# A change to a kernel

A Trainium2 kernel in raw Bass. Each change is traced through the code before it is run; then its result is given, and at the end why.

## The inputs

From the reference program:

~~~python
D_MODEL = 1024
BATCH = 1
SEQ = 256
DEPTH = 2
DEC_BATCH = 8
DEC_SEQ = 1
PAST_LEN = 2048
PAGE_SIZE = 128
A_HEADS = 6
A_NOPE = 64
A_ROPE = 32
A_VDIM = 64
Q_LORA = 256
KV_LORA = 128
ATTN_QBLOCK = 128
B_HEADS = 6
B_HDIM = 64
DIL_PATTERNS = ((128, 1), (512, 4), (2048, 16))
B_MAX_WINDOW = 2048
C_CH = 256
C_WIDTH = 31
A_WIDTH = A_HEADS * A_VDIM
B_WIDTH = B_HEADS * B_HDIM
MIX_WIDTH = A_WIDTH + B_WIDTH + C_CH
IN_COLS = Q_LORA + KV_LORA + A_ROPE + 3 * B_WIDTH + 2 * C_CH
PEER_HEADS = 8
N_KEYS = 128
N_EXPERTS = N_KEYS * N_KEYS
PEER_KDIM = 256
PEER_TOPK = 16
PEER_BLOCK = 128
ROPE_THETA = 10000.0
EPS = 1e-6
NEG_INF = -1e30
kernel_name = "hymba_mla_dilated_conformer_peer_step"
~~~

The reference program's inputs, by name, type and shape:

~~~text
x_prompt: float32 [1, 256, 1024]
x_sample: float32 [8, 1, 1024]
cache_kv_latent: float32 [2, 160, 128, 128]
cache_k_rope: float32 [2, 160, 128, 32]
state_win_k: float32 [2, 8, 2048, 6, 64]
state_win_v: float32 [2, 8, 2048, 6, 64]
state_conv: float32 [2, 8, 30, 256]
page_table: int32 [8, 16]
norm_mix: float32 [2, 1024]
w_in: float32 [2, 1024, 2080]
q_norm: float32 [2, 256]
w_uq: float32 [2, 256, 576]
kv_norm: float32 [2, 128]
w_ukv: float32 [2, 128, 768]
conv_w: float32 [2, 31, 256]
conv_b: float32 [2, 256]
conv_ln_g: float32 [2, 256]
conv_ln_b: float32 [2, 256]
w_out: float32 [2, 1024, 1024]
norm_ffn: float32 [2, 1024]
peer_wq: float32 [2, 1024, 2048]
peer_subkeys: float32 [2, 8, 2, 128, 128]
peer_u: float32 [2, 16384, 1024]
peer_v: float32 [2, 16384, 1024]
norm_final: float32 [1024]
~~~

## The kernel

This version passes the check below. Parts that the changes do not touch are left out, as marked.

~~~python
from contextlib import ExitStack
import numpy as np
import concourse.bass as bass
from concourse import mybir
F32 = mybir.dt.float32
F32R = mybir.dt.float32r
I32 = mybir.dt.int32
U32 = mybir.dt.uint32
ALU = mybir.AluOpType
ACT = mybir.ActivationFunctionType
AX = mybir.AxisListType.X
P = 128
D = 1024
KD = D // P
SEQ, NB = 256, 8
T = SEQ + NB
TOK = [(0, 128), (128, 128), (256, 8)]
DEPTH = 2
PAST, PAGE = 2048, 128
# ... lines 20 to 22 left out
NOPE, ROPE, LAT = 64, 32, 128
HD = 64
# ... lines 25 to 31 left out
PH, NK, TOPK = 8, 128, 16
NSUB = 2 * PH
EPS = 1e-6
# ... lines 35 to 40 stand in the diff
EXP_TILE = (24, 52, 34)
SLOT_TILE = {0: 31, 1: 60}
PT_TILE, PR_TILE = 42, 44
# ... lines 44 to 50 stand in the diff
XO = ((0, 1, 2), (2, 0, 1))
def job_plan():
    jobs = [(("hT", k), "VA"[k % 2]) for k in range(KD)]
    jobs += [(("z", c, t), "A") for c in range(5) for t in range(3)]
    jobs += [(("cqT", 0), "A"), (("cqT", 1), "A"), (("ckvT",), "A"), (("krT",), "A"), (("ukT",), "A")]
    jobs += [(("q", t, n), "A") for t in range(3) for n in range(2)]
    jobs += [(("qbT", g), "V") for g in range(HP)] + [(("kbT", g), "V") for g in range(HP)]
    jobs += [(("qnT", g), "A") for g in range(HP)] + [(("qrT", g), "A") for g in range(2)] + [(("qrS",), "A")]
# ... lines 59 to 107 left out
NUM = {name: n for n, (name, _) in enumerate(JOBS)}
# ... lines 109 to 111 left out
READ = {}
for _n, (_name, _who) in enumerate(JOBS):
    READ[_name] = (_who, sum(w == _who for _, w in JOBS[:_n + 1]))
def program(nc, A, C, outs):
    (y_p, y_s, lat_p, kr_p, wk_p, wv_p, cv_p, lat_s, kr_s, wk_s, wv_s, cv_s) = outs
    with ExitStack() as ctx:
        def sb(name, shape, dt=F32):
            return ctx.enter_context(nc.sbuf_tensor(name, shape, dt))
        layer_sems = []
        def sem(name):
            s = ctx.enter_context(nc.semaphore(name))
            layer_sems.append(s)
            return s
        now = [0]
        def pair(name):
            return [ctx.enter_context(nc.semaphore(f"{name}{i}")) for i in range(DEPTH)]
# ... lines 128 to 134 stand in the diff
        stat = sb("stat", [P, 16])
        bnst = sb("bnst", [P, 3, 8])
        nmx = sb("nmx", [P, 2 * NH, 2])
        den = sb("den", [P, 2 * NH, 2])
        rden = sb("rden", [P, 2 * NH, 2])
        hsel = sb("hsel", [P, 33])
        pages = sb("pages", [P, NB], I32)
# ... lines 142 to 154 left out
        rounded = {}
        with ExitStack() as view:
            for a, n in ((0, 4096), (4096, 7296), (11392, 4096), (15488, 896), (16384, 4096), (20480, 4096), (24576, 4096), (28672, 4096)):
                rounded[a] = view.enter_context(nc.sbuf_tensor(f"big_r{a}", [P, n], F32R))
        big = sb("big", [P, BIG + TAIL])
        O_HT, O_HP, O_SLOT = 8192, 8192 + KD * T, 8192 + KD * T + KD * T + 2048
        with nc.sbuf_tensor("region", [P, O_SLOT + 3 * T], F32) as region:
            pass
# ... lines 163 to 186 stand in the diff
        at = [0]
        def cut(n):
# ... lines 189 to 300 left out
        phot = cut(256)[0:64].rearrange("p (a b) -> p a b", a=TOPK)
        assert at[0] <= BIG
# ... lines 303 to 309 stand in the diff
        moved_a = pair("moved_by_scalar")
        gm_ld = pair("mixer_gain_loaded")
        small_ld = sem("small_loads")
        w_ld = [[ctx.enter_context(nc.semaphore(f"weights_{n}{i}")) for n in ("even", "odd")] for i in range(DEPTH)]
        w_first = [[ctx.enter_context(nc.semaphore(f"first_weights{n}_{i}")) for n in range(2)] for i in range(DEPTH)]
# ... lines 315 to 356 left out
        coef_ready = pair("sample_weights_ready")
# ... lines 358 to 360 left out
        hotC_ready = sem("onehot_b_by_scalar")
        g_prod = sem("gate_product")
# ... lines 363 to 377 stand in the diff
        gy_used = pair("sample_v_rows_used")
        scp_ready = sem("sample_scores_in_rows")
        tq_ready = sem("sample_tops_in_pairs")
        rsel_set = sem("sample_spread_set")
        hSx_set = pair("sample_tokens_spread")
        gz_ready = pair("sample_inputs_ready")
        gel_ready = pair("sample_gelu_ready")
        copied = pair("window_copied")
        f_gld = ctx.enter_context(nc.semaphore("final_gain_loaded"))
        store = ctx.enter_context(nc.semaphore("store"))
        past_ld = ctx.enter_context(nc.semaphore("past_loaded"))
        pastb_ld = ctx.enter_context(nc.semaphore("past_second_half_loaded"))
        pastr_ld = ctx.enter_context(nc.semaphore("past_second_half_rope_loaded"))
        erow_u_ld = [ctx.enter_context(nc.semaphore(f"u_rows_gathered{b}")) for b in range(NB)]
        erow_v_ld = [ctx.enter_context(nc.semaphore(f"v_rows_gathered{b}")) for b in range(NB)]
        rows_ready = ctx.enter_context(nc.semaphore("past_rows_ready"))
        scp_ld = ctx.enter_context(nc.semaphore("sample_scores_spread"))
# ... lines 395 to 401 stand in the diff
        cleared = ctx.enter_context(nc.semaphore("layer_cleared"))
        begun = ctx.enter_context(nc.semaphore("layer_begun"))
        x0_ready = ctx.enter_context(nc.semaphore("first_columns_final"))
        f_out, f_y = (ctx.enter_context(nc.semaphore(n)) for n in
                                     ("final_stored", "final_y"))
        moved = {"V": moved_v, "A": moved_a}
# ... lines 408 to 412 left out
        def arrive(eng, *name):
            eng.wait_ge(product[now[0]], NUM[name] + 1)
# ... lines 415 to 420 left out
        def L(name, l):
            a = A[name][bass.ds(l, 1)]
            names = " ".join("abcdef"[:len(a.shape) - 1])
            return a.rearrange(f"o {names} -> (o {names.split(' ')[0]}) {' '.join(names.split(' ')[1:])}")
        def O(ap, l):
            a = ap[bass.ds(l, 1)]
            names = "abcdef"[:len(a.shape) - 1]
            return a.rearrange(f"o {' '.join(names)} -> (o {names[0]}) {' '.join(names[1:])}")
        WCH = ([("w_in", c0, n) for c0, n in ZCH] + [("w_out", 512 * c, 512) for c in range(2)]
               + [("peer_wq", 512 * c, 512) for c in range(4)])
        W_LAST = [NUM["z", c, 2] + 1 for c in range(5)] + [NUM["xo", c, XO[c][2]] + 1 for c in range(2)]
# ... lines 432 to 438 left out
        def _(sp):
# ... lines 440 to 452 left out
            for l in range(DEPTH):
                now[0] = l
                def load_w(n):
# ... lines 456 to 460 left out
                    src = L(name, l).rearrange("(k p) c -> p k c", p=P)[:, :, c0:c0 + k]
# ... lines 462 to 466 left out
                def load_gain(m):
                    with nc.allow_non_contiguous_dma(reason="per-channel gains, a few KB"):
                        sp.dma_start(g_mix, L("norm_mix", m).rearrange("(k p) -> p k", p=P)).then_inc(gm_ld[m], 16)
                def load_first(m, i):
                    n, k = i // KD, i % KD
                    name, c0, cols = WCH[n]
                    sp.dma_start(wview(n)[:, k, :], L(name, m)[P * k:P * k + P, c0:c0 + cols]).then_inc(w_first[m][n], 16)
# ... lines 474 to 528 left out
                def load_wq(i):
                    src = L("peer_wq", l).rearrange("(k p) c -> p k c", p=P)[:, :, 512 * i:512 * i + 512]
                    sp.dma_start(wq_raw[i].rearrange("p (k c) -> p k c", k=KD), src).then_inc(wq_ld[i], 16)
                sp.wait_ge(product[now[0]], NUM["ow", 1] + 1)
                load_wq(0)
                sp.wait_ge(product[now[0]], W_LAST[5])
                load_wq(1)
                load_wq(2)
                sp.wait_ge(product[now[0]], W_LAST[6])
                load_wq(3)
# ... lines 539 to 591 stand in the diff
                sp.wait_ge(f_y, i + 1)
                dst = y_p[0, t0:t0 + n, :] if t < 2 else y_s.rearrange("b s d -> (b s) d")
                sp.dma_start(dst, fin[0:n, t, :]).then_inc(f_out, 16)
            sp.wait_ge(f_out, 16 * 3)
        @block.gpsimd
        def _(pool):
            pool.memset(ones[:, :], 1.0)
            pool.memset(stat[:, :], 1.0).then_inc(ones_set, 1)
            for l in range(DEPTH):
# ... lines 601 to 608 left out
                def load_past(b, name, done):
                    row = bass.IndirectOffsetOnAxis(ap=pidx[:, b:b + 1].bitcast(U32), axis=0)
                    dst = past_of[b] if name == "cache_kv_latent" else pastr[:, b % 4]
                    pool.indirect_dma_start(dst.rearrange("p g c -> p (g c)"), None,
                                            A[name].rearrange("l n (s t) c -> (l n s) (t c)", s=8), row).then_inc(done, 16)
# ... lines 614 to 677 left out
        def _(pe):
# ... lines 679 to 683 left out
            def turn(*name, parts):
                o = begin(*name)
                for src, rows, cols, c0 in parts:
                    mm = pe.transpose(o[0:cols, c0:c0 + rows], src, ident[0:rows, 0:rows])
                mm.then_inc(product[now[0]], 1)
            def turn_rows(name, src, first):
                for k in range(KD):
                    begin(name, k)
                for done, rows in ((2, (0, 2)), (3, (1,))):
# ... lines 693 to 698 left out
                    for t in rows:
                        t0, m = TOK[t]
                        for k in range(KD):
                            mm = pe.transpose(bank(name, k)[:, t0:t0 + m], src[0:m, t, 128 * k:128 * k + 128], ident[0:m, 0:m])
# ... lines 703 to 708 left out
            def dense(name, parts, n_out, cols, conv=False, each=None):
                o = begin(*name)
                for i, (lhs, rhs) in enumerate(parts):
# ... lines 712 to 715 left out
                    mm = pe.matmul(o[0:n_out, 0:cols], lhs, rhs, start=(i == 0), stop=(i == len(parts) - 1))
                mm.then_inc(product[now[0]], 1)
            def dense_few(name, parts, n_out, cols):
                o = begin(*name)
                sub = cols // 4
                for i, (lhs, rhs) in enumerate(parts):
                    for g in range(4):
                        mm = pe.matmul(o[32 * g:32 * g + n_out, sub * g:sub * g + sub], lhs, rhs[:, sub * g:sub * g + sub],
                                       start=(i == 0), stop=(i == len(parts) - 1), skip_group_check=True)
                mm.then_inc(product[now[0]], 1)
            def tokens(src, c0, n=128):
# ... lines 727 to 733 stand in the diff
                for c, (c0, n) in enumerate(ZCH):
                    if c < 2:
                        pe.wait_ge(w_first[l][c], 16 * KD)
                    else:
                        pe.wait_ge(w_ld[now[0]][c % 2], 16 * (c // 2))
                    for t, (t0, m) in enumerate(TOK):
                        parts = [(hT[:, k, t0:t0 + m], wview(c)[:, k, :]) for k in range(KD)]
# ... lines 741 to 770 left out
                for h in range(NH):
                    r0 = 64 * (h % 2)
# ... lines 773 to 784 left out
                def scores(u):
                    o = begin("S", u)
                    h = u % NH
                    for i, c0 in ((0, 0), (1, 128)):
                        K = 128 * (i + 1)
                        qs = slice(128 * i, 128 * i + 128)
                        if u < NH:
                            r0 = 32 * (h % 4)
                            pe.matmul(o[:, c0:c0 + K], qlT[:, h, qs], ckvT[:, 0:K], start=True, stop=False)
                            mm = pe.matmul(o[:, c0:c0 + K], qrT[r0:r0 + 32, h // 4, qs], krT[r0:r0 + 32, 0:K], start=False, stop=True)
# ... lines 795 to 915 left out
                for h in range(NH):
                    r0 = 64 * (h % 2)
                    mm = pe.matmul(o[r0:r0 + 64, NB * (h // 2):NB * (h // 2) + NB], wuv[:, HD * h:HD * h + HD], olT[:, :, h],
# ... lines 919 to 940 left out
                for g in range(5):
                    if g < 4:
                        whi, wlo = (w[g].rearrange("p (k c) -> p k c", k=KD) for w in (wq_hi, wq_lo))
                        for i in range(4):
# ... lines 945 to 958 left out
                            for k in range(KD):
                                mm = pe.matmul(o[:, 0:T], wlo[:, k, c], hiT[:, k, :], start=False, stop=(k == KD - 1))
                            mm.then_inc(product[now[0]], 1)
# ... lines 962 to 965 left out
                    if g:
                        wait_moved(pe, "pq", 4 * g - 1)
                        for t in (2, 0, 1):
                            t0, m = TOK[t]
                            o = begin("s", t, g - 1)
                            for i in range(4):
                                n = 4 * g - 4 + i
                                if t == 2:
                                    mm = pe.matmul(o[32 * i:32 * i + 32, 0:128], pqT[:, n, T - 32:T], skT[:, n, :], start=True, stop=True,
                                                   skip_group_check=True)
                                else:
                                    mm = pe.matmul(o[0:m, 128 * i:128 * i + 128], pqT[:, n, t0:t0 + m], skT[:, n, :], start=True, stop=True)
                            mm.then_inc(product[now[0]], 1)
# ... lines 979 to 1021 stand in the diff
                    if j == PR_TILE:
                        wait_moved(pe, "pT")
# ... lines 1024 to 1028 left out
                            slots(t)
                    if j == JH:
                        wait_moved(pe, "slot", 1)
# ... lines 1032 to 1047 stand in the diff
                        pe.wait_ge(gelu_done, NK)
                        pe.wait_ge(g_used, NGRP)
                        pe.wait_ge(hSx_set[now[0]], 1)
                        for half in range(2):
                            o = begin("hB", half)
                            for i in range(4):
                                mm = pe.matmul(o[:, 128 * i:128 * i + 128], hSx[:, 4 * half + i, :, :].rearrange("p b i -> p (b i)"),
                                               ident[:, :], start=True, stop=True)
                            mm.then_inc(product[now[0]], 1)
                    b = (j - GY_TILE) // STEP
                    if 0 <= b < NB and b % 2 and j == GY_TILE + STEP * b:
# ... lines 1059 to 1063 left out
                        for half in range(2):
                            for i in range(2):
                                g = 2 * half + i
                                mm = pe.matmul(o_y[32 * g:32 * g + NB, 0:512], coef[:, b - 1 + i, :], gath[i][:, 512 * half:512 * half + 512],
# ... lines 1068 to 1071 left out
        def _(act):
# ... lines 1073 to 1092 left out
            for l in range(DEPTH):
# ... lines 1094 to 1215 left out
                for t, (t0, m) in enumerate(TOK):
                    o = read("yt", t)
                    act.copy(yt[0:m, t, :], o[0:m, 0:CC]).then_inc(moved_a[now[0]], 1)
# ... lines 1219 to 1222 left out
                def query_high(i, p):
# ... lines 1224 to 1226 left out
                    act.copy(wq_hi[i][:, c], wq_raw[i][:, c]).then_inc(wq_high, 1)
                for p in range(4):
                    query_high(0, p)
                for c in range(2):
                    o = read("xo", c, 2)
                    for g in range(4):
                        e = act.copy(xoS[:, 512 * c + 128 * g:512 * c + 128 * g + 128], o[32 * g:32 * g + NB, 128 * g:128 * g + 128])
# ... lines 1234 to 1236 left out
                for t in (2, 0, 1):
                    root(l, FFN, t)
# ... lines 1239 to 1244 stand in the diff
                    if g < 4:
                        for n in range(4 * g, 4 * g + 4):
                            o = read("pq", n)
                            act.copy(pqT[:, n, :], o[:, 0:T]).then_inc(moved_a[now[0]], 1)
                            if g == 1:
                                query_high(3, n % 4)
                        if g == 0:
                            for i in range(4):
                                o = read("skT", i)
# ... lines 1254 to 1259 stand in the diff
                            o = read("s", t, g - 1)
                            if t == 2:
                                act.copy(sc[:, t, g - 1, :], o[:, 0:128]).then_inc(moved_a[now[0]], 1)
                            else:
                                act.copy(sc[0:m, t, 4 * g - 4:4 * g, :].rearrange("p n c -> p (n c)"), o[0:m, 0:512]).then_inc(moved_a[now[0]], 1)
                def slots(t):
# ... lines 1266 to 1275 stand in the diff
                    for k in range(2):
                        act.activation(hotB[g % 2][:, 2 + k, :], iota[:, :], ACT.Abs, bias=slotT[:, 1, GG * g + 2 + k:GG * g + 3 + k], scale=-1.0).then_inc(dist_ready, 1)
                    for k in range(2):
                        tk = slice(GG * g + 2 + k, GG * g + 3 + k)
# ... lines 1280 to 1310 stand in the diff
                    for t in range(2):
                        if j == EXP_TILE[t]:
                            act.wait_ge(cand_max, (1, 3)[t])
                            act.activation(sel[:, t, 2, :], sel[:, t, 2, :], ACT.Exp).then_inc(gexp, 1)
                    if j == PT_TILE:
                        o = read("pT")
                        act.copy(pselT, o[0:TOPK, 0:3 * 64]).then_inc(moved_a[now[0]], 1)
                    if j in SLOT_TILE.values():
# ... lines 1319 to 1321 left out
                        act.copy(slotT[:, :, t0:t0 + m], o[:, 0:384].rearrange("p (s c) -> p s c", s=3)[:, :, 0:m]).then_inc(moved_a[now[0]], 1)
                    if j == JH - 1:
                        wait_moved(act, "slot", 1)
                        act.activation(nw, slotT[:, 2, 0:SEQ], ACT.Copy, scale=-1.0).then_inc(dist_ready, 1)
                    if j >= JH:
                        g = j - JH
# ... lines 1328 to 1345 stand in the diff
                        if l + 1 < DEPTH:
                            root(l + 1, MIX, 2)
                        else:
# ... lines 1349 to 1355 stand in the diff
                            act.copy(hB[:, 512 * half:512 * half + 512], o[:, 0:512]).then_inc(moved_a[now[0]], 1)
                    if j == GZ_TILE + STEP * NB:
# ... lines 1358 to 1371 left out
        def _(dve):
# ... lines 1373 to 1394 left out
            def plain(m, dst, t):
                n = TOK[t][1]
                dve.tensor_scalar(dst[0:n, t, :], X[0:n, t, :], stat[0:n, t:t + 1], None, ALU.mult).then_inc(hn_ready[m], 1)
            def gained(m, dst, t):
                n = TOK[t][1]
                dve.scalar_tensor_tensor(dst[0:n, t, :], X[0:n, t, :], stat[0:n, t:t + 1], gfin[0:n, :], ALU.mult, ALU.mult).then_inc(f_y, 1)
            def rotate(x1, x2, cos, sin, ta, tb):
# ... lines 1402 to 1407 left out
                step(dve.tensor_tensor(x1, x1, tb, ALU.subtract))
                return dve.tensor_tensor(x2, x2, ta, ALU.add)
            dve.wait_ge(consts_ld, 16 * 24)
            dve.wait_ge(ones_set, 1)
# ... lines 1412 to 1418 stand in the diff
            dve.tensor_scalar(pidx[:, :], pages[:, :], 8.0, sub[:, 0:1], ALU.mult, ALU.add).then_inc(rows_ready, 1)
            for l in range(DEPTH):
# ... lines 1421 to 1464 left out
                for t in range(3):
                    x = z[:, t, QB:QB + 768].rearrange("p (h s c) -> p h s c", h=2 * NH, s=2)
                    tt = [r[:, 384 * t:384 * t + 384].rearrange("p (h c) -> p h c", h=2 * NH) for r in (ra, rb)]
                    last = rotate(x[:, :, 0, :], x[:, :, 1, :], cosB[:, t, :].unsqueeze(1).to_broadcast([P, 2 * NH, 32]),
# ... lines 1469 to 1800 left out
                def choose():
# ... lines 1802 to 1810 left out
                    settle()
                    dve.tensor_copy(tpk[:, 1, :], tpi.bitcast(U32)).then_inc(p1_ready, 1)
# ... lines 1813 to 1827 stand in the diff
                    if g >= 2:
                        dve.wait_ge(g_prod, g - 1)
                    ta = slotT[:, 0, GG * g:GG * g + GG].unsqueeze(2).to_broadcast([P, GG, P])
                    dve.tensor_tensor(hotA[g % 2], iota[:, :].unsqueeze(1).to_broadcast([P, GG, P]), ta, ALU.is_equal).then_inc(hotA_ready, 1)
                    for k in range(2):
                        tk = slice(GG * g + k, GG * g + k + 1)
                        e = dve.tensor_scalar(hotB[g % 2][:, k, :], iota[:, :], slotT[:, 1, tk], slotT[:, 2, tk], ALU.is_equal, ALU.mult)
                    e.then_inc(hotB_ready, 1)
                def gate_rows(g):
                    dve.wait_ge(g_prod, g + 1)
# ... lines 1838 to 1868 stand in the diff
                                left = 0
                    if j == PT_TILE:
                        dve.tensor_copy(rsel.rearrange("p (b k) -> p b k", b=NB),
                                        ident[0:TOPK, 0:TOPK].unsqueeze(1).to_broadcast([TOPK, NB, TOPK])).then_inc(rsel_set, 1)
# ... lines 1873 to 1882 left out
                    if JH - 1 <= j < NK - 1:
                        onehots(j - JH + 1)
                    if j >= JH:
                        gate_rows(j - JH)
                def w_low_part(j):
# ... lines 1888 to 1894 stand in the diff
                dve.tensor_copy(hSx, hS.unsqueeze(3).to_broadcast([P, KD, NB, TOPK])).then_inc(hSx_set[now[0]], 1)
# ... lines 1896 to 1902 stand in the diff
                        dve.wait_ge(erow_u_ld[r], l * 16 + 16)
                        dve.tensor_tensor_reduce(gath[r % 2], gath[r % 2], hB, 1.0, 0.0, ALU.mult, ALU.add, efl[:, r:r + 1]).then_inc(gz_ready[now[0]], 1)
# ... lines 1905 to 1920 left out
                for half in range(2):
                    dve.wait_ge(y_prod[now[0]], 2 * NK - 1 + half)
# ... lines 1923 to 1936 left out
def constants():
# ... lines 1938 to 1943 left out
        half = dim // 2
# ... lines 1945 to 1952 left out
    return {
        "ident": np.eye(P, dtype=f),
        "iota": np.tile(np.arange(P, dtype=f), (P, 1)),
# ... lines 1956 to 1960 left out
_OUTS = [(1, SEQ, D), (NB, 1, D), (DEPTH, 1, SEQ, LAT), (DEPTH, 1, SEQ, ROPE), (DEPTH, 1, SEQ, NH, HD), (DEPTH, 1, SEQ, NH, HD),
         (DEPTH, 1, CW - 1, CC), (DEPTH, NB, 1, LAT), (DEPTH, NB, 1, ROPE), (DEPTH, NB, PAST, NH, HD), (DEPTH, NB, PAST, NH, HD),
         (DEPTH, NB, CW - 1, CC)]
def kernel(**inputs):
# ... lines 1965 to 1967 left out
    arrays, A, C = {}, {}, {}
    for name, a in inputs.items():
# ... lines 1970 to 1975 stand in the diff
    outs = [nc.dram_tensor(f"out_{i}", s, F32, kind="ExternalOutput").ap() for i, s in enumerate(_OUTS)]
    program(nc, A, C, outs)
    r = _run(nc, [arrays], core_ids=[0])
    return tuple(r.results[0][f"out_{i}"] for i in range(len(_OUTS)))
~~~

## The check

Each version is built for the chip and then run in the instruction-level simulator with its race detector on. The run must end, and the outputs must be finite and agree with the reference within bounds. A version can fail by a data race, a semaphore race, a deadlock, NaN or inf, wrong values, a read of memory that it has not written, or a refusal by the build. The simulator fills memory that was never written with NaN and refuses most reads of bytes that still belong to an earlier tile.

## Change 1, to the kernel above

~~~diff
--- before.py
+++ after.py
@@ -35,6 +35,7 @@
 NEG = -1e30
 DIL = (1, 4, 16)
 UN = 4
+ROWS, HIGHS, ZB, GBK = 5, 3, 4, 4
 JH = NK // 2
 GG = 4
 NGRP = SEQ // GG
@@ -44,7 +45,8 @@
 PAST_STEP = (0, 1, 2, 3, 5, 6, 8, 9)
 WINDOW_STEP = (8, 9, 10)
 PART_STEP = 11
-V_HALF = NK // UN // 2 + 1
+COPY_EVERY = 6
+NEXT_W = 73
 MIX, FFN, LAST = 0, 5, 8
 X2_TILE = 76
 HB_TILE, GZ_TILE, GY_TILE, STEP = 1, 6, 44, 4
@@ -128,7 +130,6 @@
         X = sb("X", [P, 3, D])
         ident = sb("ident", [P, P])
         iota = sb("iota", [P, P])
-        identR = sb("identR", [P, P], F32R)
         ones = sb("ones", [P, P])
         rope = sb("rope", [P, 3, 96])
         gains = sb("gains", [P, 2 * KD + 2 + 2 * 3])
@@ -163,24 +164,28 @@
         hT = region[:, O_HT:O_HT + KD * T].rearrange("p (k t) -> p k t", k=KD)
         slotT = region[:, O_SLOT:O_SLOT + 3 * T].rearrange("p (s t) -> p s t", s=3)
         wslot = [region[:, i * 4096:(i + 1) * 4096] for i in range(2)]
-        rows_t = [region[:, 4096 + i * 1024:4096 + (i + 1) * 1024] for i in range(UN)]
+        ROW_AT = [4096 + i * 1024 for i in range(4)] + [3072]
+        rows_t = [region[:, a:a + 1024] for a in ROW_AT]
         hotA = [region[:, O_HP + KD * T + i * 512:O_HP + KD * T + (i + 1) * 512].rearrange("p (a b) -> p a b", a=GG) for i in range(2)]
         hotB = [region[:, O_HP + KD * T + 1024 + i * 512:O_HP + KD * T + 1024 + (i + 1) * 512].rearrange("p (a b) -> p a b", a=GG) for i in range(2)]
         hB = region[:, O_HT:O_HT + 1024]
         hSx = region[:, O_HT + 1024:O_HT + 2048].rearrange("p (k b i) -> p k b i", k=KD, b=NB)
         gyS = region[0:NB, O_HT:O_HT + 2048].rearrange("p (g c) -> p g c", g=4)
         gath = [region[:, O_HP + 2048 + i * 1024:O_HP + 2048 + (i + 1) * 1024] for i in range(2)]
-        partA = sb("parts_uv", [P, 4 * 1024], F32R)
-        rows_r = sb("rows_r", [P, 4 * 1024], F32R)
+        with ExitStack() as view:
+            wq_lo3 = view.enter_context(nc.sbuf_tensor("query_low3", [P, 4096], F32R))
+            wq_lo1 = view.enter_context(nc.sbuf_tensor("query_low1", [P, 4096], F32R))
+        high_r = sb("parts_high", [P, HIGHS * 1024], F32R)
+        rows_r = sb("parts_low", [P, ROWS * 1024], F32R)
         tokens_r = sb("tokens_hi", [P, KD * T], F32R)
         partB = sb("parts_hw", [P, KD * T + 2048], F32R)
         hiT = tokens_r[:, :].rearrange("p (k t) -> p k t", k=KD)
         loT = partB[:, 0:KD * T].rearrange("p (k t) -> p k t", k=KD)
-        uT = [[partA[:, (2 * i + p) * 1024:(2 * i + p + 1) * 1024] for p in range(2)] for i in range(2)]
-        vp = uT
+        hi_t = [high_r[:, i * 1024:(i + 1) * 1024] for i in range(HIGHS)]
+        lo_t = [rows_r[:, a - 3072:a - 2048] for a in ROW_AT]
         hp = [hiT[:, :, 0:SEQ], loT[:, :, 0:SEQ]]
         wq_raw = [big[:, 16384:20480], region[:, 4096:8192], big[:, 24576:28672], region[:, 0:4096]]
-        wq_lo = [rounded[16384][:, :], rows_r[:, :], rounded[24576][:, :], partA[:, :]]
+        wq_lo = [rounded[16384][:, :], wq_lo1[:, :], rounded[24576][:, :], wq_lo3[:, :]]
         wq_hi = [rounded[a][:, :] for a in (20480, 11392, 0, 28672)]
         wp = [[partB[:, (2 * i + p) * SEQ:(2 * i + p + 1) * SEQ] for p in range(2)] for i in range(UN)]
         G = big[:, 0:BIG].rearrange("p (q t j) -> p q t j", q=2, j=JH)
@@ -303,7 +308,7 @@
         gath2 = region[:, O_HP + 2048:O_HP + 4096].rearrange("p (t c) -> p t c", t=2)
         gath3 = region[:, O_HP + 1024:O_HP + 4096].rearrange("p (t c) -> p t c", t=3)
         fin = region[:, 0:3 * D].rearrange("p (t c) -> p t c", t=3)
-        gfin = region[:, 4096:4096 + D]
+        gfin = rows_t[1]
         ps = ctx.enter_context(nc.psum_tensor("ps", [P, 8, 512], F32))
         product = pair("product")
         moved_v = pair("moved_by_vector")
@@ -363,15 +368,12 @@
         g_moved = sem("gate_moved")
         g_used = sem("gate_product_used")
         w_mul = sem("late_weights_multiplied")
-        row_ld = [[ctx.enter_context(nc.semaphore(f"u_or_v_loaded{k}_{i}")) for k in range(UN)] for i in range(DEPTH)]
+        row_ld = [[ctx.enter_context(nc.semaphore(f"u_or_v_loaded{k}_{i}")) for k in range(ROWS)] for i in range(DEPTH)]
         h_high = sem("tokens_high")
-        turned = sem("u_turned")
-        uT_high = sem("uT_high")
-        uT_low = sem("uT_low")
         z_prod = sem("expert_inputs")
         gelu_done = sem("gelu_done")
-        v_high = pair("v_high")
-        v_low = pair("v_low")
+        high = pair("row_high")
+        low = pair("row_low")
         w_high = pair("weights_high")
         w_ready = pair("expert_weights")
         y_prod = pair("expert_outputs")
@@ -395,7 +397,6 @@
         tq_ld = ctx.enter_context(nc.semaphore("sample_tops_paired"))
         past_asked = ctx.enter_context(nc.semaphore("past_asked"))
         consts_ld = ctx.enter_context(nc.semaphore("consts_loaded"))
-        identR_set = ctx.enter_context(nc.semaphore("identity_r_set"))
         hsel_set = ctx.enter_context(nc.semaphore("head_selector_set"))
         ones_set = ctx.enter_context(nc.semaphore("ones_set"))
         pool_done = ctx.enter_context(nc.semaphore("gpsimd_at_layer_end"))
@@ -539,53 +540,46 @@
                 sp.wait_ge(stored, 1)
                 for n in range(NSUB):
                     sp.dma_start(sk[:, n, :], L("peer_subkeys", l)[n // 2, n % 2]).then_inc(sk_ld, 16)
-                u_l = L("peer_u", l).rearrange("(i j) d -> i j d", j=NK)
+                u_l = L("peer_uT", l)
                 v_l = L("peer_v", l).rearrange("(i j) d -> i j d", j=NK)
-                def load_row(src, j, k):
-                    sp.dma_start(rows_t[k], src[:, bass.ds(j, 1), :].rearrange("i o d -> i (o d)")).then_inc(row_ld[now[0]][k], 16)
-                sp.wait_ge(product[now[0]], W_LAST[8])
-                for k in range(UN):
-                    load_row(u_l, k, k)
-                def u_tiles(b, last):
-                    for part in range(4):
-                        src, dst = (("state_win_k", wk_s), ("state_win_v", wv_s))[part // 2]
-                        r0, r1 = ((0, PAST // 2), (PAST // 2, PAST - 1))[part % 2]
-                        for k in range(UN):
-                            sp.wait_ge(turned, b * (8 * UN) + (8 * part + 2 * k + 2))
-                            if last and part == 3:
-                                load_row(v_l, k, k)
-                            else:
-                                load_row(u_l, b * (4 * UN) + (4 * part + k + UN), k)
-                        s_ap = L(src, l)[bass.ds(b, 1), 1 + r0:1 + r1].rearrange("o r h c -> (o r) (h c)")
-                        d_ap = O(dst, l)[bass.ds(b, 1), r0:r1].rearrange("o r h c -> (o r) (h c)")
-                        sp.dma_start(d_ap, s_ap).then_inc(copied[now[0]], 16)
-                with sp.Fori(0, NB - 1) as b:
-                    u_tiles(b, False)
-                u_tiles(NB - 1, True)
-                def v_tiles(it):
-                    for k in range(UN):
-                        sp.wait_ge(v_low[now[0]], it * (2 * UN) + (2 * k + 2))
-                        load_row(v_l, it * UN + (k + UN), k)
-                with sp.Fori(0, V_HALF) as it:
-                    v_tiles(it)
-                if l + 1 < DEPTH:
-                    load_gain(l + 1)
+                def load_row(n):
+                    src = u_l[n].rearrange("p k i -> p (k i)") if n < NK else v_l[:, n - NK, :]
+                    sp.dma_start(rows_t[n % ROWS], src).then_inc(row_ld[l][n % ROWS], 16)
+                def copy_window(c):
+                    b, part = c // 4, c % 4
+                    src, dst = (("state_win_k", wk_s), ("state_win_v", wv_s))[part // 2]
+                    r0, r1 = ((0, PAST // 2), (PAST // 2, PAST - 1))[part % 2]
+                    s_ap = L(src, l)[b, 1 + r0:1 + r1].rearrange("r h c -> r (h c)")
+                    d_ap = O(dst, l)[b, r0:r1].rearrange("r h c -> r (h c)")
+                    sp.dma_start(d_ap, s_ap).then_inc(copied[l], 16)
+                sp.wait_ge(product[l], W_LAST[8])
                 for n in range(4):
-                    for k in range(UN):
-                        sp.wait_ge(v_low[now[0]], (V_HALF + n) * (2 * UN) + (2 * k + 2))
-                        load_row(v_l, (V_HALF + n) * UN + (k + UN), k)
-                        if l + 1 < DEPTH:
-                            load_first(l + 1, n * UN + k)
-                with sp.Fori(0, NK // UN - 1 - V_HALF - 4) as it:
-                    v_tiles(it + (V_HALF + 4))
+                    load_row(n)
+                sp.wait_ge(product[l], W_LAST[10])
+                load_row(4)
+                for n in range(ROWS, 2 * NK):
+                    if n - ROWS < NK:
+                        sp.wait_ge(z_prod, n - ROWS + 1)
+                    else:
+                        sp.wait_ge(y_prod[l], 2 * (n - ROWS - NK) + 2)
+                    load_row(n)
+                    c = (n - ROWS) // COPY_EVERY
+                    if (n - ROWS) % COPY_EVERY == 3 and c < 4 * NB:
+                        copy_window(c)
+                    if l + 1 < DEPTH:
+                        i = n - ROWS - NK - NEXT_W
+                        if i == -1:
+                            load_gain(l + 1)
+                        if 0 <= i < 2 * KD:
+                            load_first(l + 1, i)
                 sp.wait_ge(copied[now[0]], 16 * 4 * NB)
                 if l + 1 < DEPTH:
                     sp.wait_ge(pool_done, l + 1)
-                    sp.wait_ge(v_low[now[0]], 2 * NK - 6)
+                    sp.wait_ge(low[now[0]], 2 * NK - 3)
                     for s in layer_sems:
                         sp.sem_clear(s)
                     sp.nop().then_inc(cleared, 1)
-            sp.wait_ge(v_low[DEPTH - 1], 2 * NK)
+            sp.wait_ge(y_prod[DEPTH - 1], 2 * (NK - 4))
             sp.dma_start(gfin, A["norm_final"].rearrange("(o d) -> o d", o=1).to_broadcast([P, D])).then_inc(f_gld, 16)
             for i, t in enumerate((0, 2, 1)):
                 t0, n = TOK[t]
@@ -727,7 +721,6 @@
                 return [(src[0:m, t, c0:c0 + n], m, n, t0) for t, (t0, m) in enumerate(TOK)]
             pe.wait_ge(consts_ld, 16 * 24)
             pe.wait_ge(ones_set, 1)
-            pe.wait_ge(identR_set, 1)
             for l in range(DEPTH):
                 layer_begin(pe, l)
                 turn_rows("hT", hn, 0)
@@ -979,43 +972,28 @@
                 def slots(t):
                     m = TOK[t][1]
                     turn("slot", t, parts=[(sel[0:m, t, s, :], m, 128, 128 * s) for s in range(3)])
-                def turn_u(j):
-                    pe.wait_ge(row_ld[now[0]][j % UN], 16 * (j // UN + 1))
-                    for half in range(2):
-                        if j >= 2:
-                            pe.wait_ge(uT_low, 2 * (j - 2) + half + 1)
-                        for i in range(4):
-                            c = 4 * half + i
-                            u0 = 1024 * (j % UN) + 128 * c
-                            mm = pe.transpose(ps[:, 2 * (j % 2) + half, 128 * i:128 * i + 128].bitcast(F32R), rows_r[:, u0:u0 + 128], identR[:, :])
-                        mm.then_inc(turned, 1)
                 def z_of(j):
-                    if j >= 2:
-                        pe.wait_ge(gelu_done, j - 1)
-                    for half in range(2):
-                        pe.wait_ge(uT_low, 2 * j + half + 1)
-                        for c in range(4 * half, 4 * half + 4):
-                            for n, (a, b) in enumerate(((0, 0), (0, 1), (1, 0))):
-                                mm = pe.matmul(ps[:, 4 + j % 2, 0:SEQ], uT[j % 2][a][:, 128 * c:128 * c + 128], hp[b][:, c, :],
-                                               start=(c == 0 and n == 0), stop=(c == KD - 1 and n == 2))
+                    if j >= ZB:
+                        pe.wait_ge(gelu_done, j - ZB + 1)
+                    pe.wait_ge(low[l], j + 1)
+                    for c in range(KD):
+                        u_hi, u_lo = (p[:, 128 * c:128 * c + 128] for p in (hi_t[j % HIGHS], lo_t[j % ROWS]))
+                        for n, (a, b) in enumerate(((u_hi, 0), (u_hi, 1), (u_lo, 0))):
+                            mm = pe.matmul(ps[:, j % ZB, 0:SEQ], a, hp[b][:, c, :], start=(c == 0 and n == 0), stop=(c == KD - 1 and n == 2))
                     mm.then_inc(z_prod, 1)
                 def gates(g):
                     pe.wait_ge(hotA_ready, g + 1)
                     pe.wait_ge(hotB_ready, g + 1)
                     pe.wait_ge(hotC_ready, g + 1)
-                    if g >= 2:
-                        pe.wait_ge(g_used, g - 1)
-                        pe.wait_ge(g_moved, g - 1)
+                    if g >= GBK:
+                        pe.wait_ge(g_used, g - GBK + 1)
+                        pe.wait_ge(g_moved, g - GBK + 1)
                     for k in range(GG):
-                        mm = pe.matmul(ps[:, 6 + g % 2, 128 * k:128 * k + 128], hotA[g % 2][:, k, :], hotB[g % 2][:, k, :], start=True, stop=True)
+                        mm = pe.matmul(ps[:, 4 + g % GBK, 128 * k:128 * k + 128], hotA[g % 2][:, k, :], hotB[g % 2][:, k, :], start=True, stop=True)
                     mm.then_inc(g_prod, 1)
                 wait_moved(pe, "s", 1, 3)
-                turn_u(0)
-                turn_u(1)
                 for j in range(NK):
                     z_of(j)
-                    if j + 2 < NK:
-                        turn_u(j + 2)
                     if j == PT_TILE:
                         pe.wait_ge(p2_ready, 1)
                         turn("pT", parts=[(psel[:, s, :], 64, TOPK, 64 * s) for s in range(3)])
@@ -1032,16 +1010,17 @@
                     if j >= JH:
                         gates(j - JH)
                 def y_of(j):
+                    v_t = hi_t[(NK + j) % HIGHS], lo_t[(NK + j) % ROWS]
                     pe.wait_ge(w_ready[now[0]], j + 1)
                     for half in range(2):
-                        pe.wait_ge(v_low[now[0]], 2 * j + half + 1)
+                        if half == 0:
+                            pe.wait_ge(low[l], NK + j + 1)
                         for t in range(2):
                             for n, (a, b) in enumerate(((0, 0), (0, 1), (1, 0))):
                                 mm = pe.matmul(ps[:, 2 * half + t, :], wp[j % UN][a][:, 128 * t:128 * t + 128],
-                                               vp[j % 2][b][:, 512 * half:512 * half + 512], start=(j == 0 and n == 0),
+                                               v_t[b][:, 512 * half:512 * half + 512], start=(j == 0 and n == 0),
                                                stop=(j == NK - 1 and n == 2), skip_group_check=True)
                         mm.then_inc(y_prod[now[0]], 1)
-                pe.wait_ge(uT_low, 2 * NK)
                 for j in range(NK):
                     y_of(j)
                     if j == HB_TILE:
@@ -1239,6 +1218,14 @@
                 for k in range(KD):
                     o = arrive(act, "fT", k)
                     act.activation(hiT[:, k, :], o[:, 0:T], ACT.Copy, scale=g_ffn[:, k:k + 1]).then_inc(h_high, 1)
+                def row_high(n):
+                    act.wait_ge(row_ld[l][n % ROWS], 16 * (n // ROWS + 1))
+                    if n >= HIGHS:
+                        if n - HIGHS < NK:
+                            act.wait_ge(z_prod, n - HIGHS + 1)
+                        else:
+                            act.wait_ge(y_prod[l], 2 * (n - HIGHS - NK) + 2)
+                    act.copy(hi_t[n % HIGHS], rows_t[n % ROWS]).then_inc(high[l], 1)
                 for p in range(4):
                     query_high(1, p)
                 for g in range(5):
@@ -1254,6 +1241,9 @@
                                 act.copy(skT[:, 4 * i:4 * i + 4, :].rearrange("p n c -> p (n c)"), o[:, 0:512]).then_inc(moved_a[now[0]], 1)
                             for p in range(4):
                                 query_high(2, p)
+                    if g == 4:
+                        row_high(0)
+                        row_high(1)
                     if g:
                         for t in (2, 0, 1):
                             t0, m = TOK[t]
@@ -1266,10 +1256,6 @@
                     t0, m = TOK[t]
                     o = read("slot", t)
                     act.copy(slotT[:, :, t0:t0 + m], o[:, 0:384].rearrange("p (s c) -> p s c", s=3)[:, :, 0:m]).then_inc(moved_a[now[0]], 1)
-                def turned_high(j):
-                    for half in range(2):
-                        act.wait_ge(turned, 2 * j + half + 1)
-                        act.copy(uT[j % 2][0][:, 512 * half:512 * half + 512], ps[:, 2 * (j % 2) + half, :]).then_inc(uT_high, 1)
                 def onehots(g):
                     if g >= 1:
                         act.wait_ge(hotC_ready, g)
@@ -1280,31 +1266,16 @@
                         act.wait_ge(dist_ready, 2 * g + k + 2)
                         e = act.activation(hotB[g % 2][:, 2 + k, :], hotB[g % 2][:, 2 + k, :], ACT.Relu, bias=slotT[:, 2, tk], scale=nw[:, tk])
                     e.then_inc(hotC_ready, 1)
-                def v_half(j, half):
-                    act.wait_ge(row_ld[now[0]][j % UN], 16 * (NK // UN + j // UN + 1))
-                    if j >= 2:
-                        act.wait_ge(y_prod[now[0]], 2 * (j - 2) + half + 1)
-                    h = slice(512 * half, 512 * half + 512)
-                    act.copy(vp[j % 2][0][:, h], rows_t[j % UN][:, h]).then_inc(v_high[now[0]], 1)
-                def v_parts(j):
-                    v_half(j, 0)
-                    v_half(j, 1)
-                turned_high(0)
-                turned_high(1)
                 for j in range(NK):
-                    z_o = ps[:, 4 + j % 2, 0:SEQ]
+                    z_o = ps[:, j % ZB, 0:SEQ]
                     done = GG * max(j - JH, 0)
-                    if j == NK - 1:
-                        act.wait_ge(z_prod, NK - 1)
-                        v_parts(0)
+                    row_high(j + 2)
                     act.wait_ge(z_prod, j + 1)
                     if done:
                         if j - JH >= 3:
                             act.wait_ge(w_mul, j - JH - 2)
                         act.activation(act_t[j % 2][:, 0:done], z_o[:, 0:done], ACT.Gelu)
                     act.activation(G[:, j // JH, done:SEQ, j % JH], z_o[:, done:SEQ], ACT.Gelu).then_inc(gelu_done, 1)
-                    if j + 2 < NK:
-                        turned_high(j + 2)
                     if j == EXP_TILE[2]:
                         act.wait_ge(cand_max, 2)
                         act.activation(psel[:, 2, :], psel[:, 2, :], ACT.Exp).then_inc(gexp, 1)
@@ -1328,18 +1299,16 @@
                         act.wait_ge(g_prod, g + 1)
                         if g < NGRP - 1:
                             act.copy(G[:, 1, GG * g:GG * g + GG, g + 1:JH],
-                                     ps[:, 6 + g % 2, :].rearrange("p (a b) -> p a b", a=GG)[:, :, JH + g + 1:NK]).then_inc(g_moved, 1)
+                                     ps[:, 4 + g % GBK, :].rearrange("p (a b) -> p a b", a=GG)[:, :, JH + g + 1:NK]).then_inc(g_moved, 1)
                     if JH - 1 <= j < NK - 1:
                         onehots(j - JH + 1)
                 def w_parts(j):
                     if j >= UN:
                         act.wait_ge(y_prod[now[0]], 2 * (j - UN) + 2)
                     act.copy(wp[j % UN][0], G[:, j // JH, :, j % JH]).then_inc(w_high[now[0]], 1)
-                v_half(1, 0)
                 act.wait_ge(g_used, NGRP)
                 act.wait_ge(w_mul, JH - 1)
                 w_parts(0)
-                v_half(1, 1)
                 w_parts(1)
                 for j in range(NK):
                     if j == X2_TILE + 4:
@@ -1349,7 +1318,7 @@
                             root(l, LAST, 2)
                     if j + 2 < NK:
                         w_parts(j + 2)
-                        v_parts(j + 2)
+                        row_high(NK + j + 2)
                     if j == HB_TILE:
                         for half in range(2):
                             o = read("hB", half)
@@ -1412,7 +1381,6 @@
             dve.memset(eoff[:, :], 0.0)
             dve.nop().then_inc(x0_ready, 1)
             dve.nop().then_inc(x0_ready, 1)
-            dve.tensor_copy(identR[:, :], ident[:, :]).then_inc(identR_set, 1)
             dve.tensor_reduce(hsel[:, 0:32], ident.rearrange("p (g h) -> p h g", g=4), AX, ALU.add).then_inc(hsel_set, 1)
             dve.wait_ge(hsel_set, 1)
             dve.tensor_reduce(hsel[:, 32:33], hsel[:, NH:32], AX, ALU.add)
@@ -1813,15 +1781,15 @@
                     yield from second(0)
                     yield from sample_gates()
                     yield from second(1)
+                def row_low(n):
+                    dve.wait_ge(high[l], n + 1)
+                    dve.tensor_tensor(lo_t[n % ROWS], rows_t[n % ROWS], hi_t[n % HIGHS], ALU.subtract).then_inc(low[l], 1)
                 for g in range(3):
                     for t in range(1 if g == 2 else 2):
                         for _ in first(t, g):
                             pass
-                def turned_low(j):
-                    for half in range(2):
-                        h = slice(512 * half, 512 * half + 512)
-                        dve.wait_ge(uT_high, 2 * j + half + 1)
-                        dve.tensor_tensor(uT[j % 2][1][:, h], ps[:, 2 * (j % 2) + half, :], uT[j % 2][0][:, h], ALU.subtract).then_inc(uT_low, 1)
+                row_low(0)
+                row_low(1)
                 def onehots(g):
                     if g == 0:
                         wait_moved(dve, "slot", 1)
@@ -1838,31 +1806,21 @@
                     dve.wait_ge(gelu_done, JH + g + 1)
                     if g < NGRP - 1:
                         dve.wait_ge(g_moved, g + 1)
-                    o = ps[:, 6 + g % 2, :].rearrange("p (a b) -> p a b", a=GG)
+                    o = ps[:, 4 + g % GBK, :].rearrange("p (a b) -> p a b", a=GG)
                     a = G[:, 0, GG * g:GG * g + GG, :]
                     dve.tensor_tensor(a, a, o[:, :, 0:JH], ALU.mult)
                     a = G[:, 1, GG * g:GG * g + GG, 0:g + 1]
                     dve.tensor_tensor(a, a, o[:, :, JH:JH + g + 1], ALU.mult).then_inc(g_used, 1)
-                def v_low_part(j):
-                    for half in range(2):
-                        h = slice(512 * half, 512 * half + 512)
-                        dve.wait_ge(v_high[now[0]], 2 * j + half + 1)
-                        dve.tensor_tensor(vp[j % 2][1][:, h], rows_t[j % UN][:, h], vp[j % 2][0][:, h], ALU.subtract).then_inc(v_low[now[0]], 1)
-                turned_low(0)
-                turned_low(1)
                 side = choose()
                 left = 1
                 for j in range(NK):
                     done = GG * max(j - JH, 0)
-                    if j == NK - 1:
-                        v_low_part(0)
+                    row_low(j + 2)
                     if done:
                         dve.wait_ge(gelu_done, j + 1)
                         dve.wait_ge(g_moved, j - JH)
                         a = G[:, 1, 0:done, j - JH]
                         dve.tensor_tensor(a, a, act_t[j % 2][:, 0:done], ALU.mult).then_inc(w_mul, 1)
-                    if j + 2 < NK:
-                        turned_low(j + 2)
                     if j < JH - 1:
                         for _ in range(2):
                             if left and next(side, "end") == "end":
@@ -1888,7 +1846,6 @@
                     dve.wait_ge(w_high[now[0]], j + 1)
                     dve.tensor_tensor(wp[j % UN][1], G[:, j // JH, :, j % JH], wp[j % UN][0], ALU.subtract).then_inc(w_ready[now[0]], 1)
                 w_low_part(0)
-                v_low_part(1)
                 w_low_part(1)
                 dve.wait_ge(e_ready, 1)
                 dve.wait_ge(hotC_ready, NGRP)
@@ -1896,7 +1853,7 @@
                 for j in range(NK):
                     if j + 2 < NK:
                         w_low_part(j + 2)
-                        v_low_part(j + 2)
+                        row_low(NK + j + 2)
                     r = (j - GZ_TILE) // STEP
                     if 0 <= r < NB and j == GZ_TILE + STEP * r:
                         wait_moved(dve, "hB", 1)
@@ -1970,6 +1927,9 @@
         a = np.ascontiguousarray(a)
         arrays[f"in_{name}"] = a
         A[name] = nc.dram_tensor(f"in_{name}", a.shape, mybir.dt.from_np(a.dtype), kind="ExternalInput").ap()
+    u = arrays["in_peer_u"].reshape(DEPTH, NK, NK, KD, P)
+    arrays["in_peer_uT"] = np.ascontiguousarray(u.transpose(0, 2, 4, 3, 1))
+    A["peer_uT"] = nc.dram_tensor("in_peer_uT", (DEPTH, NK, P, KD, NK), F32, kind="ExternalInput").ap()
     for name, a in constants().items():
         arrays[f"const_{name}"] = a
         C[name] = nc.dram_tensor(f"const_{name}", a.shape, F32, kind="ExternalInput").ap()
~~~

### Trace

1. Hunks in order.
- Constants: adds `ROWS, HIGHS, ZB, GBK = 5, 3, 4, 4`, `COPY_EVERY`, `NEXT_W`; drops `V_HALF`.
- `identR` and its semaphore go.
- Layout: five row slots `ROW_AT = [4096, 5120, 6144, 7168, 3072]`, three `hi_t`, five `lo_t`, two query-low views under `high_r` and `rows_r`.
- `gfin` becomes `rows_t[1]`.
- Semaphores: `high` and `low` pairs replace `turned`, `uT_*` and `v_*`; `row_ld` gets five per layer.
- SP: loads unrolled over 256 rows, window copies and next-layer weights interleaved, new end waits.
- PE: no transposes, z in banks 0..3, gates in banks 4..7, `y_of` on the new slots.
- ACT and DVE: `row_high` and `row_low`. Host: `peer_uT`.

2. Layout. `region` is allocated and released before these tensors. In the old code the PE read `rows_r` where only `rows_t` (region 4096..8191) had been loaded, so `parts_uv` lay at region 0 and `rows_r` at 4096. Does the new order keep that? `query_low3` takes 0..4095 and `query_low1` 4096..8191, then both are released. `high_r` takes 0..3071 and `rows_r` 3072..8191. The sum is 8192 floats as before, so `tokens_r` stays at `O_HT`. `lo_t` at `a - 3072` is the same bytes as `rows_t` at `a`, so the low part is made in place. `query_low3` still overlays `wq_raw[3]`, and `query_low1` overlays `wq_raw[1]`.

3. Values of u. `u.transpose(0, 2, 4, 3, 1)` turns (l, i, j, k, p) into (l, j, p, k, i). `u_l[n]` is (p, k, i), flattened to [128, 1024]. Columns `128 * c:128 * c + 128` hold partition p = feature 128c+p, column i = expert row. That is the stationary operand which the old transpose produced, and it meets `hp[b][:, c, :]`. `L` on five dims leaves four, and `[n]` leaves three; the pattern fits. The three products are hi·hi, hi·lo, lo·hi as before.

4. First loads. Slots 0..3 overlay `wq_raw[1]`, last read for pq 4..7; `W_LAST[8]` covers it. Slot 4 at 3072 overlays `wq_raw[3]`, and `load_row(4)` follows `W_LAST[10]`. Could `row_high(0)` at ACT's `g == 4` hit `wq_lo[3]` while the PE reads it? ACT has passed `read("pq", 15)` at g=3, which needs that product. Could pqT, skT or sc lie under `hi_t`? They are written from g=0 and g=1 while region 0..4095 holds query chunk 3, so they lie elsewhere. ACT blocking there waits only for SP rows 0 and 1, whose condition is already met.

5. Row ring, z phase. n=5 goes to slot 0 after `z_prod >= 1`, the reader of row 0. n=64 goes to slot 4 after z_prod >= 60, row 59's reader. n=132 waits for 128. n=133 waits y_prod >= 2, the reader of row 128 (j=0). n=255 waits y_prod >= 246, row 250 = j 122. ACT waits `16 * (n // ROWS + 1)`: n=5 gives 32, n=129 gives 416, the 26th load of slot 4. Only one load per slot semaphore is in flight.

6. High ring. n=3 waits z_prod >= 1, n=130 waits 128, n=131 waits y_prod >= 2, and n=255 waits 2*124+2=250, the end of y 124 = row 252. DVE also reads `hi_t`, but the PE waited for `low`, so the product covers that read. DVE overwrites `rows_t` only after `high[l] >= n + 1`, after ACT's read. Counts: 2, then 128, then 126 make 256 for each semaphore, and `low[l] >= NK + j + 1` ends at 256.

7. Is there a cycle? At ACT iteration j, `row_high(j+2)` needs z(j-1), which needs low j, made by DVE at iteration j-3. z(j) needs row_low(j) from iteration j-2. That is the lead the old `turned_low(j+2)` gave, so side work waiting for `gexp` is no tighter. Gates: ACT at j=64 waits g_prod 1; the PE needs hotA, hotB and hotC 1 from iteration 63. In the y loop, ACT j=1 waits for y(0), which needs w 0 and low 129, both made before the loop. `read("hB")` at j=1 follows y_of(1), needing low 130 from j=127. `hSx_set` precedes DVE's loop. No cycle appears in the printed waits.

8. PSUM. z(4) overwrites bank 0 after gelu_done >= 1. Banks 0..3 are entered first after `wait_moved(pe, "s", 1, 3)`, exactly where the old transposes entered them. pT and slot jobs run between z tiles; the old stream filled 0..5, which leaves them 6 and 7, and the slot wait at `j == JH` comes before gates take 4..7. gates(4) waits g_used 1 and g_moved 1; gates(63) waits 60 and 60, and g_moved reaches 63. ACT and DVE do not read one gate bank together, since DVE waits g_moved; g=63 has no ACT copy. y_of(0) starts in banks 0..3: is the last Gelu read over? w_ready 1 follows w_high 1, which follows w_mul 63, which follows gelu_done 128. The chain closes. hB waits g_used 64 and gelu_done 128.

9. `wp` lies in `partB` over `loT`; the same chain puts its first write behind all z products. The dropped `pe.wait_ge(uT_low, 2 * NK)` waited only for the removed `turned_low`.

10. Next-layer weights. `load_first(1, 0)` is at n-133=73, after y 73, hence after w 73 was split; G's first half ended at 63. i=15 falls at n=221, so all 16 are issued. The old point was row 68, so this is later. The destination `wview` is left out, but the old code loaded it while region 0..8191 was live.

11. Window copies: n-5 = 3, 9, ..., 189 gives c = 0..31, 32 copies, matching `16 * 4 * NB` = 512. They now reach into the y phase. The printed waiter is SP itself after the loop; GpSimd's body is left out and is not guessed at.

12. Clear. The old `2 * NK - 6` = 250 meant v row 124's low part; the new 253 means row 252, j=124. The last printed z_prod wait is at row 130, well before it. `high`, `low` and `y_prod` are pairs and are not cleared.

13. `gfin` in slot 1. Which row is last there? 251 % 5 = 1, j=123; rows 252..255 use slots 2, 3, 4, 0. y 123 ends at y_prod 248 = `2 * (NK - 4)`. The load waits for exactly that. `fin` overlays `high_r`; its first store is tile 0, which needs final y from both halves, after the last V product.

14. Legality: ACT copy and DVE subtract stay in SBUF with fp32-sized types, in place element for element. The DVE page warns about partially overlapping operands, whereas here they coincide exactly. Semaphores drop in number, and SBUF shrinks by `identR`.

15. Weighing. No fault was found. The riskiest new access is the early final-gain load into slot 1 while V rows are live; `sp.wait_ge(y_prod[DEPTH - 1], 2 * (NK - 4))` closes it. The remaining doubt is in left-out lines: `copied` waiters and job banks. The forecast is a pass.

Verdict before the run: it passes the check (chance of passing: 86 in 100).

### Result

The version passed the check. It also gave the right result on a Trainium2 chip.

## Why change 1 passed

A near version failed with a data race:

~~~text
RaceCondition: Single-core race (core 0)
READ(parts_low) without proper synchronization with prior op WRITE(region) that updates final_gain_loaded to 16, but this READ only waited on final_gain_loaded >= 0. The prior op is SDMA packets on HWDGE queue of SP (qSPDynamicHW) engines 0,1,2,3,4,5,6,7,8,9,10,11,12,13,14,15 (#806 on engine 0).
Prior Instruction I-1479 :  SP DMACopy wait:S[row_low1]>=256 out=[dt.float32@region_set+4096:[[15256, 128], [1, 1024]]] in=[dt.float32@in_norm_final_set:[[0, 128], [1, 1024]]] queue=qSPDynamicHW mode=Copy oob_is_err=True cce_op=AluOpType.bypass single_packet=False ant_dge_precooked=True  update:S[final_gain_loaded]+=16
[cut]
~~~

From that version to this one:

~~~diff
--- before.py
+++ after.py
@@ -309,5 +309,5 @@
         gath3 = region[:, O_HP + 1024:O_HP + 4096].rearrange("p (t c) -> p t c", t=3)
         fin = region[:, 0:3 * D].rearrange("p (t c) -> p t c", t=3)
-        gfin = region[:, 4096:4096 + D]
+        gfin = rows_t[1]
         ps = ctx.enter_context(nc.psum_tensor("ps", [P, 8, 512], F32))
         product = pair("product")
@@ -580,5 +580,5 @@
                         sp.sem_clear(s)
                     sp.nop().then_inc(cleared, 1)
-            sp.wait_ge(low[DEPTH - 1], 2 * NK)
+            sp.wait_ge(y_prod[DEPTH - 1], 2 * (NK - 4))
             sp.dma_start(gfin, A["norm_final"].rearrange("(o d) -> o d", o=1).to_broadcast([P, D])).then_inc(f_gld, 16)
             for i, t in enumerate((0, 2, 1)):
~~~

The easiest place to break is the end of the ring. `gfin` shares bytes with a row slot, as it did before the change, but now the PE reads its low-part operand from those bytes, and the final gain is loaded while V rows are still in use. `ROW_AT` puts slot 1 at region 5120. `lo_t` names the same bytes through `rows_r`, so the PE's low-part operand is overwritten by any load of that slot. The last row in slot 1 is 251, V tile 123. The PE has finished with it at `y_prod` 2 × 124 = 248, and SP waits for exactly `2 * (NK - 4)`. Rows 252 to 255 lie in slots 2, 3, 4 and 0.

The near version loaded the gain at region 4096, slot 0, where row 255 lies, after `low[DEPTH - 1] >= 2 * NK`. That wait shows only that DVE has written the low part; `y_of(127)` still has to read it. The message gives `S[row_low1]>=256` on the DMA and an unordered READ of `parts_low`. The message is cut before it names the reader, but `parts_low` is the tensor behind `lo_t`, and in the printed code only the PE's matmuls read `lo_t`.

The deciding rule comes from the code and the message: a slot is free when its last reader has finished, not when its last writer has. The new wait alone would not mend it, since slot 0 at 248 is still needed for row 255. By the printed waits the move to slot 1 is what removes the fault: even `low` 256 comes after `row_high(255)` has waited for `y_prod` 250, which is past row 251. The new wait names the reader of slot 1 directly and lets the load start earlier.

The trace in hindsight. The forecast was right. Step 13 decided it: row 251 in slot 1, ended by `y_prod` 248, recounted and correct. Step 12 is false in "The last printed z_prod wait is at row 130": SP waits `z_prod, n - ROWS + 1` up to row 132, there for 128. SP also does the clearing, later in its own stream, so nothing changes.

Step 4 on what `W_LAST[8]` and `W_LAST[10]` cover, step 8 on job banks, step 10 on `wview`, and step 13 on the order of the `fin` stores rested on left-out lines. The simulator's pass settles its own doubts about `copied` waiters and banks; the chip result was right as well.

To carry over. When a late load reuses a slot of a ring, find the last row held by that very slot and wait for the engine that reads it last, also under any aliasing tensor name. A semaphore of the slot's writer is not enough, unless it comes after a wait that is past that last read.
